# A change to a kernel

A Trainium2 kernel in Tile for eight cores. Each change is traced through the code before it is run; then its result is given, and at the end why.

## The inputs

From the reference program:

~~~python
D_MODEL = 2048
BATCH = 1
SEQ = 256
DEPTH = 1
N_META = 16
POOL_WINDOWS = (2, 4, 8, 16)
POOL_GROUP = 256
POOL_WIDTH = POOL_GROUP * len(POOL_WINDOWS)
MLA_HEADS = 16
Q_LORA = 512
KV_LORA = 512
QK_NOPE = 128
QK_ROPE = 64
V_DIM = 128
QK_DIM = QK_NOPE + QK_ROPE
MLA_WIDTH = MLA_HEADS * V_DIM
ROPE_THETA = 10000.0
SOFTMAX_SCALE = QK_DIM ** -0.5
D_FF = 5632
Q_BLOCK = 128
EPS = 1e-6
SPLITS = (POOL_WIDTH,
          POOL_WIDTH + Q_LORA,
          POOL_WIDTH + Q_LORA + KV_LORA,
          POOL_WIDTH + Q_LORA + KV_LORA + QK_ROPE,
          POOL_WIDTH + Q_LORA + KV_LORA + QK_ROPE + D_MODEL)
IN_COLS = POOL_WIDTH + Q_LORA + KV_LORA + QK_ROPE + 2 * D_MODEL
kernel_name = 'hybrid_pool_mla_macaron_block'
_drawn_inputs = setup_float32
def setup_float32(seed: int = 0) -> dict:
    key = jax.random.key(0)
    ks = jax.random.split(key, 32)
    def dense(k, shape, fan_in):
        return jax.random.normal(k, shape, jnp.float32) * (fan_in ** -0.5)
    def gain(k, shape):
        return 1.0 + 0.1 * jax.random.normal(k, shape, jnp.float32)
    return {
        'x': jax.random.normal(ks[0], (BATCH, SEQ, D_MODEL), jnp.float32),
        'meta_tokens': jax.random.normal(ks[1], (N_META, D_MODEL), jnp.float32),
        'norm_ffn1_pre': gain(ks[2], (DEPTH, D_MODEL)),
        'norm_ffn1_post': gain(ks[3], (DEPTH, D_MODEL)),
        'ffn1_w_gu': dense(ks[4], (DEPTH, D_MODEL, 2 * D_FF), D_MODEL),
        'ffn1_w_down': dense(ks[5], (DEPTH, D_FF, D_MODEL), D_FF),
        'norm_mix_pre': gain(ks[6], (DEPTH, D_MODEL)),
        'norm_mix_post': gain(ks[7], (DEPTH, D_MODEL)),
        'w_in': dense(ks[8], (DEPTH, D_MODEL, IN_COLS), D_MODEL),
        'pool_w': dense(ks[9], (DEPTH, len(POOL_WINDOWS), POOL_GROUP, POOL_GROUP), POOL_GROUP),
        'pool_scale': gain(ks[10], (DEPTH, POOL_WIDTH)),
        'w_pool_o': dense(ks[11], (DEPTH, POOL_WIDTH, D_MODEL), POOL_WIDTH),
        'q_a_norm': gain(ks[12], (DEPTH, Q_LORA)),
        'w_q_b': dense(ks[13], (DEPTH, Q_LORA, MLA_HEADS * QK_DIM), Q_LORA),
        'kv_a_norm': gain(ks[14], (DEPTH, KV_LORA)),
        'w_kv_b': dense(ks[15], (DEPTH, KV_LORA, MLA_HEADS * (QK_NOPE + V_DIM)), KV_LORA),
        'w_mla_o': dense(ks[16], (DEPTH, MLA_WIDTH, D_MODEL), MLA_WIDTH),
        'w_out': dense(ks[17], (DEPTH, D_MODEL, D_MODEL), D_MODEL),
        'norm_ffn2_pre': gain(ks[18], (DEPTH, D_MODEL)),
        'norm_ffn2_post': gain(ks[19], (DEPTH, D_MODEL)),
        'ffn2_w_gu': dense(ks[20], (DEPTH, D_MODEL, 2 * D_FF), D_MODEL),
        'ffn2_w_down': dense(ks[21], (DEPTH, D_FF, D_MODEL), D_FF),
    }
def setup_float32(seed=0):
    import zlib
    import numpy as np
    out = dict(_drawn_inputs(seed))
    spreads = {}
    factors = {'q_a_norm': 4.507, 'kv_a_norm': 3.482, 'pool_scale': 3.089}
    for name, (base, spread) in spreads.items():
        noise = np.random.default_rng([zlib.crc32(name.encode()), seed]).standard_normal(out[name].shape)
        drawn = base * np.exp(spread * noise) if base else spread * noise
        out[name] = __import__('jax').numpy.asarray(drawn.astype(out[name].dtype))
    for name, factor in factors.items():
        out[name] = (out[name] * factor).astype(out[name].dtype)
    return out
def setup_inputs():
    return {k: jnp.asarray(v).astype(jnp.bfloat16) for k, v in setup_float32(0).items()}
~~~

## The kernel

This version passes the check below.

~~~python
import numpy as np
import ml_dtypes
from concourse import mybir
import concourse.bass as bass
BF = mybir.dt.bfloat16
F32 = mybir.dt.float32
ALU = mybir.AluOpType
ACT = mybir.ActivationFunctionType
C8 = ("core_a", "core_b", "hbm")
G = [list(range(8))]
D = 2048
L = 272
HALF = [(0, 144), (144, 128)]
REAL = [(16, 128), (144, 128)]
EPS = 1e-6
SCALE = 192.0 ** -0.5
def input_shard_spec():
    last = (None, None, C8)
    return {
        "ffn1_w_down": last,
        "ffn2_w_down": last,
        "w_pool_o": last,
        "w_q_b": last,
        "w_kv_b": last,
        "w_mla_o": last,
        "w_out": last,
        "norm_ffn1_post": (None, C8),
        "norm_mix_pre": (None, C8),
        "norm_mix_post": (None, C8),
        "norm_ffn2_pre": (None, C8),
        "norm_ffn2_post": (None, C8),
        "q_a_norm": (None, C8),
        "kv_a_norm": (None, C8),
    }
def _consts():
    ident = np.eye(128, dtype=np.float32)
    k = np.arange(128)
    mask = np.where(k[None, :] <= k[:, None], 0.0, -1e30).astype(np.float32)
    maskT = mask
    pos = np.arange(L, dtype=np.float32)
    inv = (10000.0 ** (-np.arange(0, 64, 2, dtype=np.float32) / 64)).astype(np.float32)
    ang = (pos[:, None] * inv[None, :]).astype(np.float32)
    ang = np.concatenate([ang, ang], axis=1)
    cos, sin = np.cos(ang).T, np.sin(ang).T
    sgn = np.where(np.arange(64) < 32, -1.0, 1.0)[:, None]
    sinm = sin * sgn
    cc = np.concatenate([cos, cos], 0)
    ss = np.concatenate([sinm, sinm], 0)
    selkv = np.zeros((128, 128), np.float32)
    selkv[1:16:2, :] = 1.0 / 512
    sel2 = np.zeros((128, 2), np.float32)
    sel2[0:16:2, 0] = 1.0 / 512
    sel2[1:16:2, 1] = 1.0 / 512
    selc = np.concatenate([selkv[0:16], sel2[0:16]], axis=1).astype(np.float32)
    tabs = np.concatenate([cc, ss], axis=1).astype(ml_dtypes.bfloat16)
    bfc = np.concatenate([ident.astype(ml_dtypes.bfloat16), maskT.astype(ml_dtypes.bfloat16)], axis=1)
    pt = np.zeros((8, 4 + L), np.float32)
    for c in range(8):
        w = (2, 4, 8, 16)[c // 2]
        for j in range(4):
            pt[c, j] = 1.0 if w >= (2 << j) else 0.0
        pt[c, 4:] = 1.0 / np.minimum(np.arange(1, L + 1), w)
    pt = np.repeat(pt[:, None, :], 128, axis=1)
    return bfc, tabs, selc, np.ascontiguousarray(pt.astype(np.float32))
def kernel(tc, ins, outs):
    from contextlib import ExitStack
    nc = tc.nc
    out = outs[0]
    bfc_np, tab_np, sel_np, pt_np = _consts()
    bfc_d = nc.inline_tensor(bfc_np, name="bfc")
    tab_d = nc.inline_tensor(tab_np, name="tabs")
    sel_d = nc.inline_tensor(sel_np, name="selc")
    pt_d = nc.inline_tensor(pt_np, name="ptab")
    psp = nc.sync.partition_id()
    E = mybir.EngineType
    with ExitStack() as es:
        wp = es.enter_context(tc.sbuf_pool(name="w", bufs=1))
        dp = es.enter_context(tc.sbuf_pool(name="dest", bufs=1))
        sp = es.enter_context(tc.sbuf_pool(name="sb", bufs=1))
        tp = es.enter_context(tc.sbuf_pool(name="tmp", bufs=2))
        pp = es.enter_context(tc.psum_pool(name="ps", bufs=1))
        V, A, Sq, P = nc.vector, nc.scalar, nc.sync, nc.gpsimd
        mm = nc.tensor.matmul
        uid = [0]
        def acc(shape, dt=F32):
            uid[0] += 1
            return pp.tile(shape, dt, name=f"acc{uid[0]}", tag="acc", bufs=6)
        def aux(shape, dt=F32):
            uid[0] += 1
            return pp.tile(shape, dt, name=f"aux{uid[0]}", tag="aux", bufs=2)
        def tmp(shape, dt=F32):
            uid[0] += 1
            if len(shape) == 2 and shape[1] <= 2:
                return tp.tile(shape, dt, name=f"t{uid[0]}", tag="tiny", bufs=12)
            k = "tf" if dt == F32 else "tb"
            return tp.tile(shape, dt, name=f"t{uid[0]}", tag=k, bufs=5 if dt == F32 else 6)
        def src(shape, name):
            return sp.tile(shape, BF, name=name, tag="src", bufs=5)
        def sbt(shape, dt, name):
            return sp.tile(shape, dt, name=name)
        def run(passes, side=()):
            side = list(side)
            for i, f in enumerate(passes):
                while side and side[0][0] <= i:
                    side.pop(0)[1]()
                f()
            for _, f in side:
                f()
        def ps_pass(*a, **k):
            return lambda: mm(*a, **k)
        chain = []
        flight = [100.0]
        def load(dst, srcap):
            i = Sq.dma_start(out=dst, in_=srcap)
            ins_ = getattr(i, "ins", i)
            n = 1
            for d in dst.shape:
                n *= d
            cost = n * 2 / 330e3 * (2.0 if dst.shape[-1] < 256 else 1.0)
            left = flight[0] - cost
            for prev, c in reversed(chain):
                left -= c
                if left < 0:
                    tc.add_manual_dep(ins_, prev.name, mybir.DependencyInfo(mybir.DependencyClass.Sync, mybir.DependencyReason.DATA), reason="bounded queue")
                    break
            chain.append((ins_, cost))
        es.enter_context(tc.manual_schedule(engines={E.PE, E.Activation}))
        x, meta = ins["x"], ins["meta_tokens"]
        xt = [wp.tile([128 if i else 16, D], BF, name=f"x{i}", tag=f"wd{i}") for i in range(3)]
        bfc = sbt([128, 256], BF, "bfcs")
        tabs = sbt([128, 2 * L], BF, "tabss")
        selc = sbt([16, 130], F32, "selcs")
        gv1 = sbt([16, 128], BF, "gv1")
        gv = sbt([17, 128], BF, "gv")
        xsa = sbt([128, 3, 256], BF, "xsa")
        xs = [xsa[0:16, 0, :], xsa[:, 1, :], xsa[:, 2, :]]
        ptab = sbt([128, 4 + L], F32, "ptabs")
        g2b = sbt([128, 256], BF, "g2b")
        A.dma_start(out=bfc[:], in_=bfc_d[:, :])
        Sq.dma_start(out=xt[1][:], in_=x[0, 0:128, :])
        Sq.dma_start(out=gv1[:], in_=ins["norm_ffn1_pre"][0, :].rearrange("(a b) -> a b", a=16))
        Sq.dma_start(out=xt[2][:], in_=x[0, 128:256, :])
        A.dma_start(out=xt[0][:], in_=meta[:, :])
        A.preload_act_table_set("natural_log_exp_and_others")
        def load_consts():
            row = 0
            for nm in ("norm_ffn1_post", "norm_mix_pre", "norm_mix_post", "norm_ffn2_pre"):
                P.dma_start(out=gv[row : row + 2, :], in_=ins[nm][0, :].rearrange("(a b) -> a b", a=2))
                row += 2
            P.dma_start(out=gv[8:16, :], in_=ins["pool_scale"][0, :].rearrange("(a b) -> a b", a=8))
            P.dma_start(out=gv[16:17, 0:64], in_=ins["q_a_norm"][:, :])
            P.dma_start(out=gv[16:17, 64:128], in_=ins["kv_a_norm"][:, :])
            P.dma_start(out=selc[:], in_=sel_d[:, :])
            load(xs[0], meta[:, bass.ds(psp * 256, 256)])
            load(xs[1], x[0, 0:128, bass.ds(psp * 256, 256)])
            load(xs[2], x[0, 128:256, bass.ds(psp * 256, 256)])
            load(tabs[:], tab_d[:, :])
            load(ptab[:], pt_d[bass.ds(psp, 1), :, :].rearrange("a p n -> (a p) n"))
            load(g2b[:], ins["norm_ffn2_post"][0:1, :].broadcast_to([128, 256]))
        ident = bfc[:, 0:128]
        mask = bfc[:, 128:256]
        selkv = selc[:, 0:128]
        sel2 = selc[:, 128:130]
        cosT = tabs[:, 0 * L : 1 * L]
        sinT = tabs[:, 1 * L : 2 * L]
        onesf = sbt([128, 128], F32, "onesf")
        V.memset(onesf[:], 1.0)
        onesd = sbt([8, 128], F32, "onesd")
        V.memset(onesd[:], 1.0 / D)
        eps = sbt([128, 1], F32, "eps")
        V.memset(eps[:], EPS)
        ones_b = sbt([128, 1], BF, "ones_b")
        V.memset(ones_b[:], 1.0)
        blk_b = sbt([128, 2], BF, "blk_b")
        V.memset(blk_b[:], 0.0)
        V.memset(blk_b[0:64, 0:1], 1.0)
        V.memset(blk_b[64:128, 1:2], 1.0)
        u_sb = sbt([128, 16 + L], F32, "u_sb")
        V.memset(u_sb[:, 0:16], 0.0)
        ssx = sbt([128, 3], F32, "ssx")
        V.memset(ssx[:], 1.0)
        identf = sbt([128, 128], F32, "identf")
        V.tensor_copy(identf[:], ident)
        def load_gu(w, i, by_columns):
            wr = w[0, :, :].rearrange("(k p) n -> p k n", p=128)
            t = wp.tile([128, 16, 1408], BF, name=f"wgu{i}", tag="wgu")
            def g(ks, a, b):
                load(t[:, ks, a:b], wr[:, ks, bass.ds(psp * 704 + a, b - a)])
            def u(ks, a, b):
                load(t[:, ks, 768 + a : 768 + b], wr[:, ks, bass.ds(psp * 704 + 5632 + a, b - a)])
            def rest(ks):
                load(t[:, ks, 704:768], wr[:, ks, bass.ds(psp * 704 + 5632 + 640, 64)])
            if by_columns:
                for k in range(4):
                    ks = slice(4 * k, 4 * k + 4)
                    g(ks, 0, 256)
                    u(ks, 0, 256)
            for k2 in range(8):
                ks = slice(2 * k2, 2 * k2 + 2)
                a = 256 if by_columns else 0
                g(ks, a, 704)
                u(ks, a, 640)
                rest(ks)
            return t
        MS = (0, 1, 2, 5, 3, 4)
        def load_down(w, i):
            wr = w[0, :, :].rearrange("(c k) n -> k c n", c=8)
            wc = w[0, :, :].rearrange("(c k) n -> c k n", c=8)
            tiles = [None] * 6
            for t in MS:
                wt = wp.tile([128, 8 if t < 5 else 4, 256], BF, name=f"wd{i}_{t}", tag=f"wd{t}")
                if t < 5:
                    for ch in range(2):
                        cs = slice(ch * 4, ch * 4 + 4)
                        load(wt[:, cs, :], wr[t * 128 : t * 128 + 128, cs, :])
                else:
                    load(wt[:].rearrange("p j n -> p (j n)"), wc[:, 640:704, :].rearrange("c (k j) n -> c k (j n)", j=4))
                tiles[t] = wt
            return tiles
        def load_sq(w, name, nk, slot):
            r = w[0, :, :].rearrange("(k p) n -> p k n", p=128)
            ts = []
            for k in range(0, nk, 8):
                t = wp.tile([128, 8, 256], BF, name=f"{name}{k}", tag=f"wd{slot + k // 8}")
                for k4 in range(2):
                    load(t[:, k4 * 4 : k4 * 4 + 4, :], r[:, k + k4 * 4 : k + k4 * 4 + 4, :])
                ts.append(t)
            return lambda k, cols: ts[k // 8][:, k % 8, cols]
        def down_passes(ps_of, w, hid, feature_major):
            n = 44
            i = 0
            for t in MS:
                for c in range(8 if t < 5 else 4):
                    yield t, c, dict(start=i == 0, stop=i == n - 1)
                    i += 1
        xg = wp.tile([128, 16, L], BF, name="xg", tag="wqkv")
        wgu1 = load_gu(ins["ffn1_w_gu"], 1, False)
        load_consts()
        shared = []
        def dest(shape, dt, name):
            t = dp.tile(shape, dt, name=name)
            shared.append(t)
            return t
        hid_d = [dest([128, 8 if m < 5 else 4, L], BF, f"hid_d{m}") for m in range(6)]
        st_d = [[dest([8, n], F32, f"st_d{j}_{h}") for h, (s, n) in enumerate(HALF)] for j in range(2)]
        hg_d = [dest([128, 8, 2 * n], BF, f"hg_d{h}") for h, (s, n) in enumerate(HALF)]
        cq_d = [dest([128, 4, n], BF, f"cq_d{h}") for h, (s, n) in enumerate(HALF)]
        ck_d = [dest([128, 4, n], BF, f"ck_d{h}") for h, (s, n) in enumerate(HALF)]
        cs_d = [dest([16, n], F32, f"cs_d{h}") for h, (s, n) in enumerate(HALF)]
        d_d = [dest([128, 8, 128], BF, f"d_d{h}") for h in range(2)]
        of_d = [dest([128, 8, 256], BF, f"of_d{h}") for h in range(2)]
        o_d = [t[:, :, 0:256] for t in of_d]
        fs_d = [dest([128, 8, 1], F32, f"fs_d{h}") for h in range(2)]
        y_d = [t[:, :, 0:256] for t in hg_d]
        cc = es.enter_context(tc.collective(replica_groups=G, shared_outs=[t[:] for t in shared], sems=48))
        sem_i = [0]
        def bcast(dst, s_ap, pat="R p f -> S p R f", sizes=None):
            s = cc.sems[sem_i[0]]
            sem_i[0] += 1
            inc = cc.remote_dma_broadcast_einops(dst, s_ap, remote_sem=s, repeat=pat, sizes=sizes)
            cc.wait_inc(s, inc, acquire=[dst])
        PACK = "R (p j) f -> S (R p) j f"
        ROW = "R p f -> S (R p) f"
        tb = [(0, 0, 16), (1, 16, 128), (2, 144, 128)]
        gpre = sbt([128, 16], F32, "gpre")
        def xpose(i, s, kh):
            ps = acc([128, 8, 128], BF)
            for k in range(8):
                kt = kh * 8 + k
                nc.tensor.transpose(ps[:, k, :], xt[i][:, kt * 128 : kt * 128 + 128], ident)
            if (i, kh) == (1, 0):
                gps = aux([128, 16], BF)
                nc.tensor.transpose(gps[:], gv1[:], ident[0:16, 0:16])
                V.tensor_copy(gpre[:], gps[:])
            dst = xg[:, kh * 8 : kh * 8 + 8, s : s + 128]
            if (i, kh) == (1, 1):
                for k in range(8):
                    A.mul(dst[:, k, :], ps[:, k, :], gpre[:, 8 + k : 9 + k])
            else:
                V.tensor_tensor(dst, ps[:], gpre[:, kh * 8 : kh * 8 + 8].unsqueeze(2).broadcast_to([128, 8, 128]), ALU.mult)
        xpose(1, 16, 0)
        xpose(1, 16, 1)
        xpose(2, 144, 0)
        ps = aux([128, 16, 16], BF)
        for kt in range(16):
            nc.tensor.transpose(ps[:, kt, :], xt[0][:, kt * 128 : kt * 128 + 128], ident[0:16, 0:16])
        V.tensor_tensor(xg[:, :, 0:16], ps[:], gpre[:].unsqueeze(2).broadcast_to([128, 16, 16]), ALU.mult)
        xpose(2, 144, 1)
        r1 = sbt([128, L], F32, "r1")
        def x_stats():
            for i, s, n in tb:
                j = wp.tile([128, D], BF, name=f"junk{i}", tag="wd3")
                A.activation(j[0:n, :], xt[i][:], ACT.Square, accum_out=ssx[0:n, i : i + 1])
            lnx = sbt([128, 3], F32, "lnx")
            A.activation(lnx[:], ssx[:], ACT.Ln, scale=1.0 / D, bias=eps[:])
            rx = sbt([128, 3], F32, "rx")
            A.activation(rx[:], lnx[:], ACT.Exp, scale=-0.5)
            A.preload_act_table_set("silu_and_others")
            return rx
        def x_rstd(rx):
            r1p = aux([128, L])
            for i, s, n in tb:
                dg = tmp([128, 128])
                V.tensor_scalar(dg[0:n, 0:n], identf[0:n, 0:n], rx[0:n, i : i + 1], None, ALU.mult)
                mm(r1p[:, s : s + n], lhsT=onesf[0:n, :], rhs=dg[0:n, 0:n], start=True, stop=True)
            V.tensor_copy(r1[:], r1p[:])
        xT = sbt([128, 2, L], BF, "xT")
        gcol = sbt([128, 17], F32, "gcol")
        gpost = sbt([128, 2], F32, "gpost")
        g2h = sbt([128, 256], F32, "g2h")
        def load_xT():
            for mf in range(2):
                ps = aux([128, L], BF)
                for i, s, n in tb:
                    nc.tensor.transpose(ps[:, s : s + n], xs[i][:, mf * 128 : mf * 128 + 128], ident[0:n, 0:n])
                V.tensor_copy(xT[:, mf, :], ps[:])
            gps = aux([128, 17], BF)
            nc.tensor.transpose(gps[:], gv[:], ident[0:17, 0:17])
            V.tensor_copy(gcol[:], gps[:])
            V.tensor_scalar(gpost[:], gcol[:, 0:2], 0.5, None, ALU.mult)
            V.tensor_scalar(g2h[:], g2b[:], 0.5, None, ALU.mult)
        def gcols(m):
            return slice(m * 128, m * 128 + 128)
        def ucols(m):
            return slice(768 + m * 128, 768 + m * 128 + 128)
        LEFT = slice(640, 768)
        rx = x_stats()
        def up1(ms, side):
            pss = {m: [acc([128, L]), acc([128, L])] if m < 5 else [aux([128, L])] for m in ms}
            def passes():
                for kt in range(16):
                    f = dict(start=kt == 0, stop=kt == 15)
                    for m in ms:
                        for q, cols in enumerate((gcols(m), ucols(m)) if m < 5 else (LEFT,)):
                            yield ps_pass(pss[m][q][:], lhsT=wgu1[:, kt, cols], rhs=xg[:, kt, :], **f)
            run(passes(), side)
            for m in ms:
                p = 128 if m < 5 else 64
                gp, up = (pss[m][0][:], pss[m][1][:]) if m < 5 else (pss[m][0][0:64, :], pss[m][0][64:128, :])
                a = tmp([128, L])
                V.tensor_tensor(a[0:p, :], gp, r1[0:p], ALU.mult)
                b = tmp([128, L], BF)
                V.tensor_tensor(b[0:p, :], up, r1[128 - p : 128], ALU.mult)
                t = tmp([128, L], BF)
                A.activation(t[0:p, :], a[0:p, :], ACT.Silu)
                hd = sp.tile([p, L], BF, name=f"hida_{m}", tag="hid", bufs=6)
                V.tensor_tensor(hd[:], t[0:p, :], b[0:p, :], ALU.mult)
                if m < 5:
                    bcast(hid_d[m][:], hd[:])
                else:
                    bcast(hid_d[m][:], hd[:], PACK, dict(j=4))
        up1([0, 1, 2, 5], [(70, lambda: x_rstd(rx))])
        flight[0] = 4.0
        wd1 = load_down(ins["ffn1_w_down"], 1)
        flight[0] = 3.2
        wina = wp.tile([128, 16, 320], BF, name="wina")
        wing = wp.tile([128, 16, 512], BF, name="wing")
        wr = ins["w_in"][0, :, :].rearrange("(k p) n -> p k n", p=128)
        for c0, n, o in ((1024, 64, 0), (1536, 64, 64), (None, 64, 128), (0, 128, 192)):
            for kh in range(2):
                ks = slice(8 * kh, 8 * kh + 8)
                load(wina[:, ks, o : o + n], wr[:, ks, 2048:2112] if c0 is None else wr[:, ks, bass.ds(psp * n + c0, n)])
        wqr = wp.tile([128, 4, 2, 64], BF, name="wqr")
        up1([3], ())
        up1([4], [(10, load_xT)])
        A.preload_act_table_set("natural_log_exp_and_others")
        wqkv = wp.tile([128, 4, 896], BF, name="wqkv", tag="wqkv")
        wq_c = ins["w_q_b"][0, :, :].rearrange("(q j) n -> q j n", j=4)
        load(wqkv[:, :, 0:384], wq_c)
        for e in range(2):
            load(wqr[:, :, e, :], wq_c[:, :, e * 192 + 128 : e * 192 + 192])
        load(wqkv[:, :, 384:896], ins["w_kv_b"][0, :, :].rearrange("(q j) n -> q j n", j=4))
        for q, c in enumerate((2112, 4160)):
            for k4 in range(4):
                ks = slice(4 * k4, 4 * k4 + 4)
                load(wing[:, ks, q * 256 : q * 256 + 256], wr[:, ks, bass.ds(psp * 256 + c, 256)])
        def rstd_from(st, n, name):
            ps = aux([128, n])
            mm(ps[:], lhsT=onesd[:], rhs=st, start=True, stop=True)
            ln = tmp([128, 144])
            A.activation(ln[:, 0:n], ps[:], ACT.Ln, bias=eps[:])
            r = sp.tile([128, n], F32, name=name, tag=name if "rstd" in name else "rs", bufs=1 if "rstd" in name else 2)
            A.activation(r[:], ln[:, 0:n], ACT.Exp, scale=-0.5)
            return r
        def send_stats(v, n, st, name):
            ps = aux([1, n])
            sq = tmp([128, 2, n], BF)
            if isinstance(v, list):
                for i in range(2):
                    A.activation(sq[:, i, :], v[i], ACT.Square)
            else:
                A.activation(sq[:], v, ACT.Square)
            for i in range(2):
                mm(ps[:], lhsT=ones_b[:], rhs=sq[:, i, :], start=i == 0, stop=i == 1)
            s1 = sp.tile([1, n], F32, name=name, tag="row", bufs=3)
            A.copy(s1[:], ps[:])
            bcast(st, s1[:], ROW)
        h1 = [sbt([128, 2, n], F32, f"h1_{h}") for h, (s, n) in enumerate(HALF)]
        h2 = [sbt([128, 2, 128], F32, f"h2_{h}") for h in range(2)]
        rstd2 = [None, None]
        rstd3 = [None, None]
        def norm_add(ys, h, n, res, gp_cols, g_cols, hnew, dst, tag):
            st0, st1 = st_d[0][h][:, 0:n], st_d[1][h][:, 0:n]
            def one():
                send_stats(ys if isinstance(ys, list) else ys[:], n, st0, f"s1{tag}")
            def two():
                r = rstd_from(st0, n, f"r{tag}")
                hg = src([128, 2, n], f"hg{tag}")
                for mf in range(2):
                    t = tmp([128, 144])
                    V.scalar_tensor_tensor(t[:, 0:n], ys[mf] if isinstance(ys, list) else ys[:, mf, :], gp_cols[:, mf : mf + 1], r[:], ALU.mult, ALU.mult)
                    V.tensor_tensor(hnew[:, mf, :], t[:, 0:n], res[:, mf, :], ALU.add)
                    A.mul(hg[:, mf, :], hnew[:, mf, :], g_cols[:, mf : mf + 1])
                bcast(dst, hg[:].rearrange("p m n -> p (m n)"))
            def three():
                send_stats(hnew[:], n, st1, f"s2{tag}")
            return one, two, three
        def down1(side):
            seq = list(down_passes(None, None, None, True))
            ps = [[acc([128, n]) for _ in range(2)] for s, n in HALF]
            def passes():
                for part in (seq[:36], seq[36:]):
                    for h, (s, n) in enumerate(HALF):
                        for mf in range(2):
                            for t, c, f in part:
                                yield ps_pass(ps[h][mf][:], lhsT=wd1[t][:, c, mf * 128 : mf * 128 + 128], rhs=hid_d[t][:, c, s : s + n], **f)
            cs = [
                norm_add([p[:] for p in ps[h]], h, n, xT[:, :, s : s + n], gpost, gcol[:, 2:4], h1[h], hg_d[h][:], f"c{h}")
                for h, (s, n) in enumerate(HALF)
            ]
            run(passes(), side(cs))
            return cs
        kpe = [sbt([128, n], BF, f"kpe{h}") for h, (s, n) in enumerate(HALF)]
        kno = [sbt([128, 2, n], BF, f"kno{h}") for h, (s, n) in enumerate(HALF)]
        def hgk(h, kt):
            n = HALF[h][1]
            return hg_d[h][:, kt // 2, kt % 2 * n : kt % 2 * n + n]
        def rstd2_step(h):
            rstd2[h] = rstd_from(st_d[1][h][:], HALF[h][1], f"rstd2_{h}")
        def lat(h, side):
            s, n = HALF[h]
            cps, kps, ups = tiles = [acc([128, n]) for _ in range(3)]
            def passes():
                for kt in range(16):
                    for j, c in enumerate((0, 128, 192)):
                        yield ps_pass(tiles[j][:], lhsT=wina[:, kt, c : c + 128], rhs=hgk(h, kt), start=kt == 0, stop=kt == 15)
            run(passes(), side)
            r = rstd2[h]
            cg = src([128, n], f"cg{h}")
            V.scalar_tensor_tensor(cg[:], cps[:], gcol[:, 16:17], r[:], ALU.mult, ALU.mult)
            bcast(cq_d[h][:], cg[0:64, :], PACK, dict(j=4))
            bcast(ck_d[h][:], cg[64:128, :], PACK, dict(j=4))
            sq = tmp([128, 144], BF)
            A.activation(sq[:, 0:n], cps[:], ACT.Square)
            r2 = sp.tile([2, n], F32, name=f"r2{h}", tag="row2", bufs=2)
            A.activation(r2[:], r[0:2, :], ACT.Square)
            def stats():
                ps = aux([2, n])
                mm(ps[:], lhsT=blk_b[:], rhs=sq[:, 0:n], start=True, stop=True)
                s2 = sp.tile([2, n], F32, name=f"cs2{h}", tag="row", bufs=3)
                V.tensor_tensor(s2[:], ps[:], r2[:], ALU.mult)
                bcast(cs_d[h][:], s2[:], ROW)
            def pool():
                V.tensor_tensor(u_sb[:, 16 + s : 16 + s + n], ups[:], r[:], ALU.mult)
                rs, rn = REAL[h]
                cur, c0 = u_sb, 16
                for j, (sh, back) in enumerate(((1, 14), (2, 12), (4, 8), (8, 0))):
                    nx = tmp([128, 160])
                    w = rn + back
                    a = rs - back
                    V.scalar_tensor_tensor(nx[:, 0:w], cur[:, c0 + a - sh : c0 + a - sh + w], ptab[:, j : j + 1], cur[:, c0 + a : c0 + a + w], ALU.mult, ALU.add)
                    cur, c0 = nx, -a
                t = tmp([128, 128])
                V.tensor_tensor(t[:], cur[:, c0 + rs : c0 + rs + rn], ptab[:, 4 + rs : 4 + rs + rn], ALU.mult)
                dd = src([128, 128], f"dd{h}")
                V.tensor_tensor(dd[:], t[:], u_sb[:, 16 + rs : 16 + rs + rn], ALU.subtract)
                bcast(d_d[h][:], dd[:])
            def rope():
                k0 = tmp([64, 144])
                V.tensor_tensor(k0[:, 0:n], kps[0:64, :], r[0:64], ALU.mult)
                k1 = tmp([64, 144])
                V.tensor_tensor(k1[:, 0:n], k0[:, 0:n], cosT[0:64, s : s + n], ALU.mult)
                k2 = tmp([64, 144])
                V.tensor_tensor(k2[0:32, 0:n], k0[32:64, 0:n], sinT[0:32, s : s + n], ALU.mult)
                V.tensor_tensor(k2[32:64, 0:n], k0[0:32, 0:n], sinT[32:64, s : s + n], ALU.mult)
                V.tensor_tensor(kpe[h][0:64, :], k1[:, 0:n], k2[:, 0:n], ALU.add)
                V.tensor_tensor(kpe[h][64:128, :], k1[:, 0:n], k2[:, 0:n], ALU.add)
            return stats, pool, rope
        kt_tiles = [(0, 16), (16, 128), (144, 128)]
        vt = [None] * 3
        qn = [[None, None], [None, None]]
        qpe = [None, None]
        rq = [None, None]
        rkv = [None, None]
        cols = {}
        def keys_of(h):
            s, n = HALF[h]
            return [(i, a, b) for i, (a, b) in enumerate(kt_tiles) if s <= a < s + n]
        def c_stats(h):
            s, n = HALF[h]
            ps = aux([128, n])
            mm(ps[:], lhsT=selkv, rhs=cs_d[h][:], start=True, stop=True)
            ps2 = aux([128, 4])
            for q, (i, a, b) in enumerate(keys_of(h)):
                mm(ps2[0:b, 2 * q : 2 * q + 2], lhsT=cs_d[h][:, a - s : a - s + b], rhs=sel2, start=True, stop=True)
            ln = tmp([128, 144])
            A.activation(ln[:, 0:n], ps[:], ACT.Ln, bias=eps[:])
            rkv[h] = sp.tile([128, n], F32, name=f"rkv{h}", tag="rkv", bufs=1)
            A.activation(rkv[h][:], ln[:, 0:n], ACT.Exp, scale=-0.5)
            for q, (i, a, b) in enumerate(keys_of(h)):
                ln2 = tmp([128, 2])
                A.activation(ln2[0:b, :], ps2[0:b, 2 * q : 2 * q + 2], ACT.Ln, bias=eps[0:b])
                rc = sbt([128, 2], F32, f"rc{i}")
                A.activation(rc[0:b, :], ln2[0:b, :], ACT.Exp, scale=-0.5)
                cols[i] = rc
            rq[h] = sbt([128, 1], F32, f"qs{h}")
            V.tensor_scalar(rq[h][:], cols[h + 1][:, 0:1], SCALE, None, ALU.mult)
        def qkv(h, side=()):
            s, n = HALF[h]
            rs, rn = REAL[h]
            o = rs - s
            cq, ck = cq_d[h], ck_d[h]
            kts = keys_of(h)
            qp = acc([128, 2, rn])
            rp = acc([128, rn])
            kp = acc([128, 2, n])
            vps = {i: (acc if b == 128 else aux)([128, 256]) for i, a, b in kts}
            wq_r = wqkv[:, :, 0:384].rearrange("p j (e k) -> p j e k", e=2)
            wkv_r = wqkv[:, :, 384:896].rearrange("p j (e k) -> p j e k", e=2)
            def passes():
                f = [dict(start=j == 0, stop=j == 3) for j in range(4)]
                for hd in range(2):
                    for j in range(4):
                        yield ps_pass(qp[:, hd, :], lhsT=wq_r[:, j, hd, 0:128], rhs=cq[:, j, o : o + rn], **f[j])
                for j in range(4):
                    yield ps_pass(rp[:], lhsT=wqr[:, j].rearrange("p e k -> p (e k)"), rhs=cq[:, j, o : o + rn], **f[j])
                for hd in range(2):
                    for j in range(4):
                        yield ps_pass(kp[:, hd, :], lhsT=wkv_r[:, j, hd, 0:128], rhs=ck[:, j, :], **f[j])
                for i, a, b in sorted(kts, key=lambda k: -k[2]):
                    for j in range(4):
                        yield ps_pass(vps[i][0:b, :], lhsT=ck[:, j, a - s : a - s + b], rhs=wkv_r[:, j, :, 128:256], **f[j])
            run(passes(), side)
            q = sbt([128, 2, rn], BF, f"qn{h}")
            A.copy(q[:], qp[:])
            qn[h] = [q[:, hd, :] for hd in range(2)]
            q1 = tmp([128, 128])
            V.tensor_tensor(q1[:], rp[:], cosT[:, rs : rs + rn], ALU.mult)
            q2 = tmp([128, 128])
            for g in range(4):
                d, e = slice(32 * g, 32 * g + 32), slice(32 * (g ^ 1), 32 * (g ^ 1) + 32)
                V.tensor_tensor(q2[d, :], rp[e, :], sinT[d, rs : rs + rn], ALU.mult)
            qpe[h] = sbt([128, rn], BF, f"qpe{h}")
            V.tensor_tensor(qpe[h][:], q1[:], q2[:], ALU.add)
            V.tensor_tensor(kno[h][:], kp[:], rkv[h][:].unsqueeze(1).broadcast_to([128, 2, n]), ALU.mult)
            for i, a, b in kts:
                v = sbt([128, 256], BF, f"v{i}")
                A.mul(v[0:b, :], vps[i][0:b, :], cols[i][0:b, 1:2])
                vt[i] = v
        def attn(h):
            nk = HALF[h][0] + HALF[h][1]
            kts = [(i, a, b) for i, (a, b) in enumerate(kt_tiles) if a < nk]
            last = kts[-1]
            ps = [None, None]
            p = [None, None]
            pT = [None, None]
            osb = src([128, 2, 128], f"osb{h}")
            def scores():
                for hd in range(2):
                    ps[hd] = acc([128, nk])
                    for hh in range(h + 1):
                        s, n = HALF[hh]
                        rows = slice(hd * 64, hd * 64 + 64)
                        own = hh == h
                        mm(ps[hd][:, s : s + n], lhsT=qn[h][hd], rhs=kno[hh][:, hd, :], start=True, stop=False, skip_group_check=True)
                        mm(ps[hd][:, s : s + n], lhsT=qpe[h][rows, :], rhs=kpe[hh][rows, :], start=False, stop=not own, skip_group_check=True)
                        if own:
                            mm(ps[hd][:, last[1] : last[1] + 128], lhsT=ident, rhs=mask, start=False, stop=True, skip_group_check=True)
                for hd in range(2):
                    mx = tmp([128, 1])
                    V.reduce_max(mx[:], ps[hd][:], axis=mybir.AxisListType.X)
                    nb = tmp([128, 1])
                    V.tensor_scalar(nb[:], mx[:], rq[h][:], -1.0, ALU.mult, ALU.mult)
                    e = tmp([128, L])
                    sm = tmp([128, 1])
                    A.activation(e[:, 0:nk], ps[hd][:], ACT.Exp, scale=rq[h][:], bias=nb[:], accum_out=sm[:])
                    rs = tmp([128, 1])
                    V.reciprocal(rs[:], sm[:])
                    p[hd] = tmp([128, L], BF)
                    A.mul(p[hd][:, 0:nk], e[:, 0:nk], rs[:])
            def flip():
                for hd in range(2):
                    tps = aux([128, 3, 128], BF)
                    pT[hd] = sp.tile([128, 3, 128], BF, name=f"pT{h}{hd}", tag="pT", bufs=2)
                    for i, a, b in kts:
                        nc.tensor.transpose(tps[0:b, i, :], p[hd][:, a : a + b], ident)
                    V.tensor_copy(pT[hd][0:16, 0, :], tps[0:16, 0, :])
                    nf = len(kts) - 1
                    A.copy(pT[hd][:, 1 : 1 + nf, :], tps[:, 1 : 1 + nf, :])
            def pv():
                ops = acc([128, 2, 128])
                for hd in range(2):
                    for i, a, b in kts:
                        mm(ops[:, hd, :], lhsT=vt[i][0:b, hd * 128 : hd * 128 + 128], rhs=pT[hd][0:b, i, :], start=i == 0, stop=i == len(kts) - 1)
                A.copy(osb[:], ops[:])
                bcast(o_d[h], osb[:].rearrange("p m n -> p (m n)"))
            return scores, flip, pv
        sig = [sbt([128, 4, 128], F32, f"sig{h}") for h in range(2)]
        def sigmoid(dst, z, e):
            A.activation(e, z, ACT.Exp, scale=-1.0)
            V.tensor_scalar(e, e, 1e30, 1.0, ALU.min, ALU.add)
            A.activation(e, e, ACT.Ln)
            A.activation(dst, e, ACT.Exp, scale=-1.0)
        def gates(h, q, side=()):
            s, n = HALF[h]
            rs, rn = REAL[h]
            o = rs - s
            ps = acc([128, 2, 128])
            def passes():
                for j in range(2):
                    c = q * 256 + j * 128
                    for kt in range(16):
                        yield ps_pass(ps[:, j, :], lhsT=wing[:, kt, c : c + 128], rhs=hgk(h, kt)[:, o : o + rn], start=kt == 0, stop=kt == 15)
            run(passes(), side)
            z = tmp([128, 2, 128])
            V.tensor_tensor(z[:], ps[:], rstd2[h][:, o : o + rn].unsqueeze(1).broadcast_to([128, 2, rn]), ALU.mult)
            e = tmp([128, 2, 128])
            sigmoid(sig[h][:, 2 * q : 2 * q + 2, :], z[:], e[:])
        ypg = [sbt([128, 2, 128], F32, f"ypg{h}") for h in range(2)]
        def pool_mix(h):
            ysc = sp.tile([128, 8, 128], BF, name=f"ysc{h}", tag="ysc", bufs=1)
            for g2 in range(2):
                ps = acc([128, 4, 128])
                for q in range(4):
                    g, mo = g2 * 2 + q // 2, q % 2
                    for kk in range(2):
                        mm(ps[:, q, :], lhsT=wpw[:, g * 2 + kk, mo * 128 : mo * 128 + 128], rhs=d_d[h][:, g * 2 + kk, :], start=kk == 0, stop=kk == 1)
                V.tensor_tensor(ysc[:, g2 * 4 : g2 * 4 + 4, :], ps[:], gcol[:, 8 + g2 * 4 : 12 + g2 * 4].unsqueeze(2).broadcast_to([128, 4, 128]), ALU.mult)
            return ysc
        def pool_out(h, ysc):
            ps = acc([128, 2, 128])
            for mf in range(2):
                for k in range(8):
                    mm(ps[:, mf, :], lhsT=wpo(k, slice(mf * 128, mf * 128 + 128)), rhs=ysc[:, k, :], start=k == 0, stop=k == 7)
            V.tensor_tensor(ypg[h][:], ps[:], sig[h][:, 0:2, :], ALU.mult)
        def sq_passes(ps, w, rhs):
            for mf in range(2):
                for kt in range(16):
                    yield ps_pass(ps[:, mf, :], lhsT=w(kt, slice(mf * 128, mf * 128 + 128)), rhs=rhs[:, kt // 2, kt % 2 * 128 : kt % 2 * 128 + 128], start=kt == 0, stop=kt == 15)
        def mla_out(h, side=()):
            ysb = src([128, 2, 128], f"ysb{h}")
            ps = acc([128, 2, 128])
            run(sq_passes(ps, wmo, o_d[h]), side)
            t = tmp([128, 2, 128])
            V.tensor_tensor(t[:], ps[:], sig[h][:, 2:4, :], ALU.mult)
            V.tensor_tensor(ysb[:], t[:], ypg[h][:], ALU.add)
            bcast(y_d[h], ysb[:].rearrange("p m n -> p (m n)"))
        def wout(h, side=()):
            o = REAL[h][0] - HALF[h][0]
            ps = acc([128, 2, 128])
            run(sq_passes(ps, wou, y_d[h]), side)
            return norm_add(ps, h, 128, h1[h][:, :, o : o + 128], gcol[:, 4:6], gcol[:, 6:8], h2[h], o_d[h], f"h{h}")
        h2t = [None, None]
        def h2tok(h):
            hb = tmp([128, 2, 128], BF)
            V.tensor_copy(hb[:], h2[h][:])
            ps = aux([128, 256], BF)
            for mf in range(2):
                nc.tensor.transpose(ps[:, mf * 128 : mf * 128 + 128], hb[:, mf, :], ident)
            t = sbt([128, 256], BF, f"h2t{h}")
            V.tensor_copy(t[:], ps[:])
            h2t[h] = t
        def rstd3_step(h):
            rstd3[h] = rstd_from(st_d[1][h][:, 0:128], 128, f"rstd3_{h}")
        def up2(h, m, side=(), silu=True):
            s = REAL[h][0]
            ps = acc([128, 2, 128])
            cs = (gcols(m), ucols(m)) if m < 5 else (LEFT,)
            def passes():
                for q, cols in enumerate(cs):
                    for kt in range(16):
                        yield ps_pass(ps[:, q, :], lhsT=wgu2[:, kt, cols], rhs=o_d[h][:, kt // 2, kt % 2 * 128 : kt % 2 * 128 + 128], start=kt == 0, stop=kt == 15)
            run(passes(), side)
            p = 128 if m < 5 else 64
            r = rstd3[h]
            ab = tmp([128, 2, 128])
            if m < 5:
                V.tensor_tensor(ab[:], ps[:], r[:].unsqueeze(1).broadcast_to([128, 2, 128]), ALU.mult)
            else:
                V.tensor_tensor(ab[0:64, 0, :], ps[0:64, 0, :], r[0:64], ALU.mult)
                V.tensor_tensor(ab[0:64, 1, :], ps[64:128, 0, :], r[0:64], ALU.mult)
            hd = sp.tile([p, 128], BF, name=f"hidb{h}_{m}", tag="hid", bufs=6)
            t = tmp([128, 128])
            if silu:
                A.activation(t[0:p, :], ab[0:p, 0, :], ACT.Silu)
                V.tensor_tensor(hd[:], t[0:p, :], ab[0:p, 1, :], ALU.mult)
            else:
                gu = tmp([128, 128])
                V.tensor_tensor(gu[0:p, :], ab[0:p, 0, :], ab[0:p, 1, :], ALU.mult)
                e1 = tmp([128, 128])
                sigmoid(t[0:p, :], ab[0:p, 0, :], e1[0:p, :])
                V.tensor_tensor(hd[:], gu[0:p, :], t[0:p, :], ALU.mult)
            dst = hid_d[m][:, :, s : s + 128]
            if m < 5:
                bcast(dst, hd[:])
            else:
                bcast(dst, hd[:], PACK, dict(j=4))
        def down2(h, side=()):
            s = REAL[h][0]
            ps = acc([128, 256])
            run((ps_pass(ps[:], lhsT=hid_d[t][:, c, s : s + 128], rhs=wd2[t][:, c, :], **f) for t, c, f in down_passes(None, None, None, False)), side)
            sq = tmp([128, 256], BF)
            sf = tmp([128, 1])
            A.activation(sq[:], ps[:], ACT.Square, accum_out=sf[:])
            bcast(fs_d[h][:], sf[:])
            t = tmp([128, 256])
            V.tensor_tensor(t[:], ps[:], g2h[:], ALU.mult)
            return t
        def final(h, t):
            ss = sbt([128, 1], F32, f"fss{h}")
            V.reduce_sum(ss[:], fs_d[h][:], axis=mybir.AxisListType.XY)
            ln = tmp([128, 1])
            A.activation(ln[:], ss[:], ACT.Ln, scale=1.0 / D, bias=eps[:])
            r = tmp([128, 1])
            A.activation(r[:], ln[:], ACT.Exp, scale=-0.5)
            o = src([128, 256], f"fin{h}")
            V.scalar_tensor_tensor(o[:], t[:], r[:], h2t[h][:], ALU.mult, ALU.add)
            bcast(o_d[h], o[:])
            for q in range(2):
                ts = slice(q * 64, q * 64 + 64)
                (Sq, A)[q].dma_start(out=out[0, h * 128 + q * 64 : h * 128 + q * 64 + 64, :].rearrange("t (c n) -> t c n", c=8), in_=o_d[h][ts])
        def warm(n):
            ps = aux([128, 128])
            for _ in range(n):
                mm(ps[:], lhsT=ident, rhs=ident, start=True, stop=True)
        c0, c1 = down1(lambda cs: [(170, cs[0][0])])
        wpw = wp.tile([128, 8, 256], BF, name="wpw", tag="wd0")
        for g2 in range(2):
            load(wpw[:, g2 * 4 : g2 * 4 + 4, :], ins["pool_w"][0, g2 * 2 : g2 * 2 + 2, :, :].rearrange("g (k p) n -> p (g k) n", p=128))
        wpo = load_sq(ins["w_pool_o"], "wpo", 8, 1)
        wmo = load_sq(ins["w_mla_o"], "wmo", 16, 2)
        wou = load_sq(ins["w_out"], "wou", 16, 4)
        wgu2 = load_gu(ins["ffn2_w_gu"], 2, True)
        warm(6)
        c1[0]()
        warm(20)
        c0[1]()
        warm(8)
        c1[1]()
        warm(10)
        c0[2]()
        warm(8)
        c1[2]()
        stats0, pool0, rope0 = lat(0, [(40, lambda: rstd2_step(0))])
        stats1, pool1, rope1 = lat(1, [(8, stats0), (40, lambda: rstd2_step(1))])
        rope0()
        qkv(0, [(8, stats1), (16, lambda: c_stats(0))])
        a0 = attn(0)
        pool0()
        gates(0, 0, [(18, a0[0])])
        gates(0, 1, [(28, a0[1])])
        rope1()
        qkv(1, [(8, a0[2]), (20, lambda: c_stats(1))])
        a1 = attn(1)
        ysc = pool_mix(0)
        pool1()
        a1[0]()
        pool_out(0, ysc)
        mla_out(0, [(20, a1[1])])
        gates(1, 0, [(4, a1[2])])
        gates(1, 1)
        d0 = wout(0)
        ysc = pool_mix(1)
        d0[0]()
        pool_out(1, ysc)
        mla_out(1, [(16, d0[1])])
        warm(10)
        d0[2]()
        warm(10)
        up2(0, 0, [(24, lambda: rstd3_step(0))], False)
        d1 = wout(1)
        wd2 = load_down(ins["ffn2_w_down"], 2)
        up2(0, 1, [(10, d1[0])], False)
        up2(0, 2, [(12, d1[1])], False)
        up2(0, 3, [(16, d1[2])], False)
        up2(0, 5, [(8, lambda: h2tok(0))], False)
        up2(0, 4, [(10, lambda: rstd3_step(1))], False)
        A.preload_act_table_set("silu_and_others")
        up2(1, 0, [(8, lambda: h2tok(1))])
        for m in MS[1:]:
            up2(1, m)
        A.preload_act_table_set("natural_log_exp_and_others")
        t0 = down2(0)
        final(0, t0)
        t1 = down2(1)
        final(1, t1)
~~~

## The check

Each version is built for the chip and then run in the instruction-level simulator with its race detector on. The run must end, and the outputs must be finite and agree with the reference within bounds. A version can fail by a data race, a semaphore race, a deadlock, NaN or inf, wrong values, a read of memory that it has not written, or a refusal by the build. The simulator fills memory that was never written with NaN and refuses most reads of bytes that still belong to an earlier tile. Tile gives a tile its slot at its first write; tiles of one tag take their slots in the order in which the code first writes them, while other ready work may be reordered; a deadlock over slots is found when the kernel is built.

## Change 1, to the kernel above

~~~diff
--- before.py
+++ after.py
@@ -45,6 +45,7 @@
     sgn = np.where(np.arange(64) < 32, -1.0, 1.0)[:, None]
     sinm = sin * sgn
     cc = np.concatenate([cos, cos], 0)
+    sinm = np.concatenate([sinm[32:], sinm[:32]], 0)
     ss = np.concatenate([sinm, sinm], 0)
     selkv = np.zeros((128, 128), np.float32)
     selkv[1:16:2, :] = 1.0 / 512
@@ -94,6 +95,9 @@
                 return tp.tile(shape, dt, name=f"t{uid[0]}", tag="tiny", bufs=12)
             k = "tf" if dt == F32 else "tb"
             return tp.tile(shape, dt, name=f"t{uid[0]}", tag=k, bufs=5 if dt == F32 else 6)
+        def ptmp(shape):
+            uid[0] += 1
+            return tp.tile(shape, F32, name=f"t{uid[0]}", tag="tp", bufs=4)
         def src(shape, name):
             return sp.tile(shape, BF, name=name, tag="src", bufs=5)
         def sbt(shape, dt, name):
@@ -132,7 +136,7 @@
         selc = sbt([16, 130], F32, "selcs")
         gv1 = sbt([16, 128], BF, "gv1")
         gv = sbt([17, 128], BF, "gv")
-        xsa = sbt([128, 3, 256], BF, "xsa")
+        xsa = sp.tile([128, 3, 256], BF, name="xsa", tag="ysc", bufs=1)
         xs = [xsa[0:16, 0, :], xsa[:, 1, :], xsa[:, 2, :]]
         ptab = sbt([128, 4 + L], F32, "ptabs")
         g2b = sbt([128, 256], BF, "g2b")
@@ -179,7 +183,7 @@
         V.memset(u_sb[:, 0:16], 0.0)
         ssx = sbt([128, 3], F32, "ssx")
         V.memset(ssx[:], 1.0)
-        identf = sbt([128, 128], F32, "identf")
+        identf = sp.tile([128, 128], F32, name="identf", tag="h1_1", bufs=1)
         V.tensor_copy(identf[:], ident)
         def load_gu(w, i, by_columns):
             wr = w[0, :, :].rearrange("(k p) n -> p k n", p=128)
@@ -286,7 +290,7 @@
             nc.tensor.transpose(ps[:, kt, :], xt[0][:, kt * 128 : kt * 128 + 128], ident[0:16, 0:16])
         V.tensor_tensor(xg[:, :, 0:16], ps[:], gpre[:].unsqueeze(2).broadcast_to([128, 16, 16]), ALU.mult)
         xpose(2, 144, 1)
-        r1 = sbt([128, L], F32, "r1")
+        r1 = sp.tile([128, L], F32, name="r1", tag="h1_0", bufs=1)
         def x_stats():
             for i, s, n in tb:
                 j = wp.tile([128, D], BF, name=f"junk{i}", tag="wd3")
@@ -395,7 +399,7 @@
             s1 = sp.tile([1, n], F32, name=name, tag="row", bufs=3)
             A.copy(s1[:], ps[:])
             bcast(st, s1[:], ROW)
-        h1 = [sbt([128, 2, n], F32, f"h1_{h}") for h, (s, n) in enumerate(HALF)]
+        h1 = [sp.tile([128, 2, n], F32, name=f"h1_{h}", tag=f"h1_{h}", bufs=1) for h, (s, n) in enumerate(HALF)]
         h2 = [sbt([128, 2, 128], F32, f"h2_{h}") for h in range(2)]
         rstd2 = [None, None]
         rstd3 = [None, None]
@@ -476,15 +480,15 @@
                 V.tensor_tensor(dd[:], t[:], u_sb[:, 16 + rs : 16 + rs + rn], ALU.subtract)
                 bcast(d_d[h][:], dd[:])
             def rope():
-                k0 = tmp([64, 144])
+                k0 = ptmp([128, 160])[0:64, 0:144]
                 V.tensor_tensor(k0[:, 0:n], kps[0:64, :], r[0:64], ALU.mult)
-                k1 = tmp([64, 144])
-                V.tensor_tensor(k1[:, 0:n], k0[:, 0:n], cosT[0:64, s : s + n], ALU.mult)
-                k2 = tmp([64, 144])
-                V.tensor_tensor(k2[0:32, 0:n], k0[32:64, 0:n], sinT[0:32, s : s + n], ALU.mult)
-                V.tensor_tensor(k2[32:64, 0:n], k0[0:32, 0:n], sinT[32:64, s : s + n], ALU.mult)
-                V.tensor_tensor(kpe[h][0:64, :], k1[:, 0:n], k2[:, 0:n], ALU.add)
-                V.tensor_tensor(kpe[h][64:128, :], k1[:, 0:n], k2[:, 0:n], ALU.add)
+                k1 = ptmp([128, 160])[0:64, 0:144]
+                P.tensor_tensor(k1[:, 0:n], k0[:, 0:n], cosT[0:64, s : s + n], ALU.mult)
+                k2 = ptmp([128, 160])[0:64, 0:144]
+                P.tensor_tensor(k2[0:32, 0:n], k0[32:64, 0:n], sinT[32:64, s : s + n], ALU.mult)
+                P.tensor_tensor(k2[32:64, 0:n], k0[0:32, 0:n], sinT[0:32, s : s + n], ALU.mult)
+                P.tensor_tensor(kpe[h][0:64, :], k1[:, 0:n], k2[:, 0:n], ALU.add)
+                P.tensor_tensor(kpe[h][64:128, :], k1[:, 0:n], k2[:, 0:n], ALU.add)
             return stats, pool, rope
         kt_tiles = [(0, 16), (16, 128), (144, 128)]
         vt = [None] * 3
@@ -549,7 +553,7 @@
             q2 = tmp([128, 128])
             for g in range(4):
                 d, e = slice(32 * g, 32 * g + 32), slice(32 * (g ^ 1), 32 * (g ^ 1) + 32)
-                V.tensor_tensor(q2[d, :], rp[e, :], sinT[d, rs : rs + rn], ALU.mult)
+                V.tensor_tensor(q2[d, :], rp[e, :], sinT[e, rs : rs + rn], ALU.mult)
             qpe[h] = sbt([128, rn], BF, f"qpe{h}")
             V.tensor_tensor(qpe[h][:], q1[:], q2[:], ALU.add)
             V.tensor_tensor(kno[h][:], kp[:], rkv[h][:].unsqueeze(1).broadcast_to([128, 2, n]), ALU.mult)
@@ -747,36 +751,32 @@
         c0[1]()
         warm(8)
         c1[1]()
-        warm(10)
-        c0[2]()
-        warm(8)
-        c1[2]()
-        stats0, pool0, rope0 = lat(0, [(40, lambda: rstd2_step(0))])
+        warm(45)
+        stats0, pool0, rope0 = lat(0, [(4, c0[2]), (12, c1[2]), (46, lambda: rstd2_step(0))])
         stats1, pool1, rope1 = lat(1, [(8, stats0), (40, lambda: rstd2_step(1))])
         rope0()
         qkv(0, [(8, stats1), (16, lambda: c_stats(0))])
         a0 = attn(0)
         pool0()
-        gates(0, 0, [(18, a0[0])])
+        gates(0, 0, [(20, a0[0])])
+        rope1()
         gates(0, 1, [(28, a0[1])])
-        rope1()
         qkv(1, [(8, a0[2]), (20, lambda: c_stats(1))])
         a1 = attn(1)
+        pool1()
         ysc = pool_mix(0)
-        pool1()
         a1[0]()
         pool_out(0, ysc)
-        mla_out(0, [(20, a1[1])])
-        gates(1, 0, [(4, a1[2])])
-        gates(1, 1)
+        mla_out(0, [(24, a1[1])])
+        gates(1, 0, [(6, a1[2])])
+        ysc = pool_mix(1)
         d0 = wout(0)
-        ysc = pool_mix(1)
-        d0[0]()
+        gates(1, 1, [(10, d0[0])])
         pool_out(1, ysc)
-        mla_out(1, [(16, d0[1])])
-        warm(10)
+        mla_out(1, [(0, d0[1])])
+        warm(14)
         d0[2]()
-        warm(10)
+        warm(8)
         up2(0, 0, [(24, lambda: rstd3_step(0))], False)
         d1 = wout(1)
         wd2 = load_down(ins["ffn2_w_down"], 2)
~~~

### Trace

1. Hunks, in order.
- `_consts`: the halves of `sinm` are swapped before `ss`.
- `ptmp`: new tag `tp`, 4 buffers, F32.
- `xsa` goes to tag `ysc` (1 buffer), `identf` to tag `h1_1`, `r1` to tag `h1_0`; the two `h1` tiles name these tags.
- `rope`: `k0`, `k1`, `k2` come from `ptmp`; five products and sums move from `V` to `P`, and the `sinT` rows change.
- `qkv`: `sinT[d]` becomes `sinT[e]`.
- Main sequence: `c0[2]` and `c1[2]` go into `lat(0)`; `rope1` moves before `gates(0, 1)`; `pool1` moves before `pool_mix(0)`; `pool_mix(1)` and `wout(0)` move before `gates(1, 1)`; `d0[0]` becomes a side of `gates(1, 1)` at pass 10; `d0[1]` moves from pass 16 to pass 0 of `mla_out(1)`; warm counts change.

2. Sine table. The new rows 0:32 hold the old rows 32:64, and the reverse. In `rope`, `k2[0:32]` takes `k0[32:64]` times new `sinT[32:64]`, which is the old rows 0:32, the same factor as before. `k2[32:64]` takes new rows 0:32, the old 32:64. In `qkv` with g=0, d is 0:32 and e is 32:64, so new `sinT[e]` is old `sinT[d]`. For g=3, d is 96:128 and e is 64:96; `ss` repeats the 64 rows, so the same holds. Values agree.

3. Pool operands. Does any Pool instruction touch PSUM? `kps` is read only by the remaining `V.tensor_tensor(k0...)`. `k0`, `k1`, `k2`, `cosT`, `sinT` and `kpe` are all SBUF. Both inputs of `k2[0:32]` now start at partition 32, and both inputs of `k2[32:64]` start at 0. The outputs start elsewhere, and the Trainium skill does not say whether GpSimd limits that. The skill's GPSIMD page warns that consecutive Pool instructions are no barrier between its cores. `k2` and `k1` pass from Pool to Pool here, so a wait is needed; Tile generates the semaphores from tracked accesses, and these are ordinary tile accesses.

4. `tp` slots. `rope0` writes k0, k1, k2 in slots 0 to 2. `rope1` writes k0 in slot 3, then k1 and k2 wait for earlier `rope0` tiles, whose last readers are the `kpe[0]` adds. Those adds need nothing from `rope1`. No cycle.

5. Shared tags. `xsa` is filled by three loads and last read by the transposes in `load_xT`; `ysc0` is first written in `pool_mix(0)`, much later. `identf` is last read in `x_rstd`, at pass 70 of the first `up1`; `h1_1` is first written by `c1[1]`. `r1` is last read in `up1([4])`; `h1_0` is first written by `c0[1]`. First writes follow code order in each tag. The space sum falls: xsa 1536, identf 512 and r1 1088 bytes are absorbed by slots of 2048, 1024 and 1152, against 4·640 = 2560 added.

6. `lat(0)`. It has 48 passes, so sides at 4, 12 and 46 all fire inside. Its first pass waits for `hg_d[0]`, sent by every core's `c0[1]`, already issued before. At 46, `rstd2_step(0)` waits for `st_d[1][0]`, sent by `c0[2]` at pass 4 on each core. No core's pass 4 needs another's pass 46. `r = rstd2[h]` is read after `run`. The sends close without a cycle.

7. PSUM slots around `gates(1, 1)`. `wout(0)` keeps one `acc` until `d0[1]`. Meanwhile `gates(1, 1)` and `pool_out(1)` take one each, and `mla_out(1)` writes its own only after `d0[1]`. Six buffers suffice. `rope1` and `pool1` moving earlier releases `kps` and `ups` sooner. `pool_mix(1)` writes the second `ysc` after `pool_out(0)` has read the first.

8. Local values. `gates(1, 1)` fills `sig[1][:, 2:4]` before `mla_out(1)` reads it, and `pool_out(1)` needs only `sig[1][:, 0:2]` from `gates(1, 0)`. `d0[0]` squares the PSUM of `wout(0)`, complete before `gates(1, 1)`. Right.

9. Remote writes over reused buffers. `y_d = [t[:, :, 0:256] for t in hg_d]`, so `mla_out(1)` on core B writes slot B of `hg_d[1]` on every core A. For h=1, `2 * n` is 256, so a whole slot is covered. Readers of the old contents of `hg_d[1]` on A are `lat(1)`, `gates(1, 0)` and `gates(1, 1)`. What stops B's write before A's last `gates(1, 1)` read?

10. Before the change: A ran `gates(1, 1)`, then `wout(0)`, then `d0[0]`. The matmuls of `send_stats` followed the gate matmuls on TensorE, where the skill's TensorE page says MATMULs start and complete in program order. So A's arrival in `st_d[0][0]` implied its gate reads were done. B's `mla_out(1)` ran `d0[1]` at pass 16; its `rstd_from` matmul reads `st_d[0][0]` from all eight cores, so passes 16 to 31 and the broadcast of `ysb1` came after those reads on every core.

11. After the change: `gates(1, 1, [(10, d0[0])])`. Its passes are 32: j=0 with kt 0 to 15, then j=1 with kt 0 to 15. A issues passes 0 to 9, then the statistics matmuls and the row broadcast, then passes 10 to 31. Pass 10 reads `hgk(1, 10)` in slot 5; pass 16 starts again at slot 0; pass 31 reads slot 7. The row sent to B orders only passes 0 to 9. B can receive it, run `d0[1]` at pass 0 of `mla_out(1)`, finish its 32 passes and broadcast into A's slot B while A has passes left.

12. Does another dependence of B's `mla_out(1)` order it? `o_d[1]` comes from A's `a1[2]`, at pass 6 of `gates(1, 0)`, earlier still. `sig[1]` and `ypg[1]` are B's own. The `d0[1]` broadcast into `o_d[0]` is read only in `up2`, later. B's local readers of `hg_d[1]` are finished, but these say nothing of A's. The only remaining guard would lie inside `remote_dma_broadcast_einops` or `cc.wait_inc(..., acquire=[dst])`; the printed lines show an arrival count with one semaphore per send and no signal from the receiver back to the sender. Passes 10 to 31 on A and B's write are unordered.

13. Other reuse. `y_d[0]` over `hg_d[0]`: `mla_out(0)` needs `o_d[0]` from A's `a0[2]` inside `qkv(1)`, after both `gates(0, ...)`. `o_d[0]` rewritten by `d0[1]`: it needs A's `d0[0]`, after `mla_out(0)` on A. `st_d[1][0]` rewritten by `d0[2]`: `rstd2_step(0)` lies long before. All ordered.

14. Weighing. Tables, slots, space and Pool operands hold. The one fault found is the remote write of `y_d[1]` against passes 10 to 31 of `gates(1, 1)` on a peer. In time the write probably lands after the reads, so values would likely survive, but no order enforces it, and a race detector judges order. The forecast is a data race on `hg_d[1]`; the doubt is an unseen receiver signal in the broadcast.

Verdict before the run: it fails with a data race (chance of passing: 30 in 100).

### Result

The version failed with a data race.

~~~text
concourse.bass_interp.WorkerRaceCondition: Worker process crashed during simulation: 1 (exit code 1), 2 (exit code 1), 3 (exit code 1), 4 (exit code 1), 5 (exit code 1), 6 (exit code 1), 7 (exit code 1), 8 (exit code 1)
Worker 1 raised bass_rust.RaceCondition: Multi-core race on hg_d1_199: prior op issued by core 0, current op issued by core 2 (detected on core 0)
WRITE(hg_d1_199) without proper synchronization with prior op READ(hg_d1_199) which is core 0 PE instruction #1836, but this WRITE is only synchronized with core 0 PE instructions through #1814.
Prior Instruction I-1723 :  PE Matmult out=[dt.float32@acc170_1693_set+128:[[256, 128], [1, 128]]] in=[dt.bfloat16@hg_d1_199_set+512:[[2048, 128], [1, 128]], dt.bfloat16@wing_488_set+2432:[[8192, 128], [1, 128]]] start_tensor_calc=False stop_tensor_calc=False tile_size=(128, 128) tile_position=(0, 0) ldweights=False  layer=timed_kernel
Current Instruction I-1814 :  PL RemoteDMABroadcastHostgenTriggerAnt wait:S[DVE_88]>=124 out=[dt.bfloat16@hg_d1_199_set:[[2048, 128], [1, 2048]]] in=[dt.bfloat16@ysb1_1760_set:[[256, 128], [1, 256]]] contiguous_bytes=512 remote_sem=126 remote_sem_name=collective_25_88 local_sem_update=SyncUpdate(sync_type='semaphore', id=170, ant_name='DMAHOSTGEN2_88', update_mode='sem-add-imm', update_value=16, update_reg=None) src_stride_d=0 src_stride_i=262144 src_stride_j=0 dst_stride_s=512 dst_stride_i=262144 dst_stride_j=0 dim_i=128 dim_j=1 dst_shared=False cce=0 cce_dtype=0 replica_group_size=8 port_pee [cut]
Prior Instruction Traceback:
File "kernel.py", line 774, in kernel
gates(1, 1, [(10, d0[0])])
File "kernel.py", line 628, in gates
run(passes(), side)
File "kernel.py", line 110, in run
f()
File "kernel.py", line 114, in <lambda>
return lambda: mm(*a, **k)
~~~

## Trying a fix

Step 11 found it. The prior read, `wing_488_set+2432` (4·512 + 384) with `hg_d1_199_set+512`, is j=1, kt=4: pass 20 of `gates(1, 1)` on core 0. The write sends `ysb1_1760_set` from core 2. `d0[0]` must follow pass 31.

~~~diff
--- before.py
+++ after.py
@@ -772,5 +772,5 @@
         ysc = pool_mix(1)
         d0 = wout(0)
-        gates(1, 1, [(10, d0[0])])
+        gates(1, 1, [(32, d0[0])])
         pool_out(1, ysc)
         mla_out(1, [(0, d0[1])])
~~~

The passes number 0 to 31, so `run` calls `d0[0]` after the loop. Its statistics matmuls then follow every read of the old contents of `hg_d[1]` in TensorE order, and each peer's `d0[1]` waits for that row before its `ysb1` leaves. First writes keep their order in every tag, and no tile or semaphore is added. The other reused buffers recount as ordered. What remains is a later fault that the stopped run hid. Chance of passing: 88 in 100.

The patched version passed the check.

The pass confirms that the row sent after pass 31 orders core 2's write behind core 0's reads; the patched version was not run on a chip. This cures the fault with no more order than the reuse of `hg_d[1]` needs. It gives up the overlap of `d0[0]` with passes 10 to 31, but keeps `wout(0)` before `gates(1, 1)`. A plain `d0[0]()` between `gates(1, 1)` and `pool_out(1, ysc)` would give the same order (not run).

## Why change 1 failed

A remote write over a buffer needs a chain from the receiver's last read of it, and the arrival of a row covers only the work ordered before its send. That the write must be synchronised with that read is the message's own wording. Before the change, `d0[0]` followed all of `gates(1, 1)`.

On a chip the peer's 32 passes and a remote transfer probably outlast core 0's remaining 22 passes (not run), so values would likely survive, but no order enforces it.

The trace in hindsight. Steps 9 to 12 decided it, and the message confirms their pair. Step 4 is false in a detail: "earlier `rope0` tiles, whose last readers are the `kpe[0]` adds". If slots are taken in turn, the `k1` of `rope1` takes slot 0, the `k0` of `rope0`, whose last readers are the two `k2` products; of the two slots taken again, only slot 1 ends with the adds. No cycle follows either way.

The result settles step 12's doubt about a hidden receiver signal: none ordered this write. As used here, `cc.wait_inc` runs nothing itself; it makes the receiving core's later accesses of the acquired buffer wait for the count, and tells the sender nothing about earlier reads. Step 3 rested on Tile's waits between Pool instructions; the patched version keeps those lines, and its pass in the simulator settles nothing about them on a chip. Step 14's "values would likely survive" is a timing guess, not run.

To carry over. When a send that peers use as their go-ahead moves ahead of other work, here into the middle of a matmul loop, check whether the work now after it still reads a buffer that a peer may overwrite after receiving that send, with nothing later to order the write.
